# A change to a kernel

A Trainium2 kernel in raw Bass. Each change is traced through the code before it is run; then its result is given, and at the end why.

## The inputs

From the reference program:

~~~python
D_MODEL = 1024
BATCH = 1
SEQ = 1024
DEPTH = 1
A_W = D_MODEL // 2
CONV_A = 31
B_W = D_MODEL // 2
CONV_B = 3
C_HEADS = 8
C_HEAD_DIM = 64
C_W = C_HEADS * C_HEAD_DIM
Q_BLOCK = 128
M_HEADS = 4
M_HEAD_DIM = 64
M_W = M_HEADS * M_HEAD_DIM
MEM_LEN = 256
N_BRANCH = 4
ALPHA = (2.0 * DEPTH) ** 0.25
BETA = (8.0 * DEPTH) ** -0.25
LN_EPS = 1e-5
SPLITS = (
    2 * A_W, A_W,
    B_W, B_W, B_W, B_W,
    C_W, C_W, C_W, C_HEADS, C_W,
    M_W, M_W,
    N_BRANCH * D_MODEL,
)
IN_COLS = sum(SPLITS)
SPLIT_CUTS = tuple(int(c) for c in np.cumsum(SPLITS)[:-1])
kernel_name = 'hybrid_gated_conformer_shortconv_fox_memxattn'
_drawn_inputs = setup_inputs
def setup_inputs(seed: int = 0) -> dict:
    key = jax.random.key(seed)
    ks = jax.random.split(key, 20)
    f32 = jnp.float32
    nrm = lambda k, shape, scale: jax.random.normal(k, shape, f32) * scale
    return {
        'x': nrm(ks[0], (BATCH, SEQ, D_MODEL), 1.0),
        'mem': nrm(ks[1], (BATCH, MEM_LEN, D_MODEL), 1.0),
        'w_in': nrm(ks[2], (DEPTH, D_MODEL, IN_COLS), D_MODEL ** -0.5),
        'b_forget': jax.random.uniform(ks[3], (DEPTH, C_HEADS), f32, 1.0, 5.0),
        'conv_a_w': nrm(ks[4], (DEPTH, CONV_A, A_W), CONV_A ** -0.5),
        'conv_a_b': nrm(ks[5], (DEPTH, A_W), 0.02),
        'ln_a_g': 1.0 + nrm(ks[6], (DEPTH, A_W), 0.05),
        'ln_a_b': nrm(ks[7], (DEPTH, A_W), 0.02),
        'conv_b_w': nrm(ks[8], (DEPTH, CONV_B, B_W), CONV_B ** -0.5),
        'w_kv_mem': nrm(ks[9], (DEPTH, D_MODEL, 2 * M_W), D_MODEL ** -0.5),
        'mem_ln_g': 1.0 + nrm(ks[10], (D_MODEL,), 0.05),
        'mem_ln_b': nrm(ks[11], (D_MODEL,), 0.02),
        'p_a': nrm(ks[12], (DEPTH, A_W, D_MODEL), BETA * A_W ** -0.5),
        'p_b': nrm(ks[13], (DEPTH, B_W, D_MODEL), BETA * B_W ** -0.5),
        'p_c': nrm(ks[14], (DEPTH, C_W, D_MODEL), BETA * C_W ** -0.5),
        'p_m': nrm(ks[15], (DEPTH, M_W, D_MODEL), BETA * M_W ** -0.5),
        'w_out': nrm(ks[16], (DEPTH, D_MODEL, D_MODEL), BETA * D_MODEL ** -0.5),
        'ln_g': 1.0 + nrm(ks[17], (DEPTH, D_MODEL), 0.05),
        'ln_b': nrm(ks[18], (DEPTH, D_MODEL), 0.02),
    }
def setup_inputs(seed=0):
    import zlib
    import numpy as np
    out = dict(_drawn_inputs(seed))
    spreads = {}
    factors = {'mem': 5.878,
     'b_forget': 188.16,
     'conv_a_b': 64.0,
     'ln_a_g': 200.0,
     'ln_a_b': 200.0,
     'w_kv_mem': 5.636,
     'mem_ln_g': 8.0,
     'mem_ln_b': 22.44,
     'p_m': 5.514,
     'ln_b': 2.909,
     'conv_a_w': 2.865,
     'conv_b_w': 8.0,
     'p_b': 8.0,
     'p_c': 64.0}
    for name, (base, spread) in spreads.items():
        noise = np.random.default_rng([zlib.crc32(name.encode()), seed]).standard_normal(out[name].shape)
        drawn = base * np.exp(spread * noise) if base else spread * noise
        out[name] = __import__('jax').numpy.asarray(drawn.astype(out[name].dtype))
    for name, factor in factors.items():
        out[name] = (out[name] * factor).astype(out[name].dtype)
    return out
~~~

## The kernel

This version passes the check below. Parts that the changes do not touch are left out, as marked.

~~~python
from contextlib import ExitStack
import concourse.bass as bass
from concourse import mybir
F32 = mybir.dt.float32
F32R = mybir.dt.float32r
ACT = mybir.ActivationFunctionType
ALU = mybir.AluOpType
AX = mybir.AxisListType
P = 128
BIG = 1.0e30
def hybrid_mixer(nc, xT, x, mem, w_in, b_forget, conv_a_wT, conv_a_b, ln_a_g, ln_a_b, conv_b_wT,
                 w_kv_mem, mem_ln_g, mem_ln_b, p_a, p_b, p_c, p_m, w_out, ln_g, ln_b, out):
    D, T = xT.shape
    KT = D // P
    HALF = T // 2
    NT = T // P
    DT = D // P
# ... lines 18 to 25 left out
    M_W = w_kv_mem.shape[1] // 2
    M_HEADS = M_W // DH
    CT = A_W // P
    MP = M_W // P
# ... lines 30 to 32 left out
    assert A_W == B_W == C_W == CT * P and A_W & (A_W - 1) == 0 and CT == 4 and NT == 8 and MT == 2 and MP == 2
    assert KT == 8 and DT == 8
# ... lines 35 to 41 left out
    PAIRS = ([("a_v", 0), ("a_u", 0), ("a_v", 1), ("a_u", 1)]
             + [(name, i) for i in range(2) for name in ("b_c", "b_h", "b_gate", "b_b")]
             + [("g", i) for i in range(4 * DT // 2)] + [("a_gate", 0), ("a_gate", 1)])
# ... lines 45 to 64 left out
    S_M = S_C + 4 * CT
    S_P = S_M + 1
    BR_A, BR_B, BR_C, BR_M = 0, 1, 2, 3
    P_TILES = ([(BR_A, dt) for dt in range(DT)] + [(BR_B, dt) for dt in range(DT)] + [(BR_C, 0), (BR_C, 1)]
               + [(BR_M, dt) for dt in range(DT)] + [(BR_C, dt) for dt in range(2, DT)])
    S_END = S_P + len(P_TILES)
    TILE = {S_P + n: bd for n, bd in enumerate(P_TILES)}
    S_OF = {bd: s for s, bd in TILE.items()}
    IN_M = 2 * DT
    def p_k(s):
        return MP if TILE[s][0] == BR_M else CT
    OU = NT // 2
    OSEQ = [(u, p) for u in range(OU) for p in ORDER]
    NOQ = len(OSEQ)
    OSLOT = {up: j for j, up in enumerate(OSEQ)}
    O_RING = 5
    OUT_B = {1: 0, 5: 1, 6: 2, 2: 3, 7: 4, 3: 5, 4: 6}
    LAST_C = S_END - 2
    def half_no(s, h):
# ... lines 84 to 97 stand in the diff
    BASE = (nc.sbuf_base + 63) // 64 * 64
    KB = 1024
    def at_(name, shape, dt, off):
        return nc.alloc_sbuf_tensor_at(name, shape, dt, offset=BASE + off)
    KH = KT // 2
    xT_hi = at_("xT_hi", [P, 2, KT, HALF], F32R, 0)
    xT_lo = at_("xT_lo", [P, 2, KT, HALF], F32R, 32 * KB)
# ... lines 105 to 169 left out
    zm_raw = at_("zm_raw", [P, MP, T], F32, 104 * KB)
    zm_lo = at_("zm_lo", [P, MP, T], F32R, 104 * KB)
    zm_hi = at_("zm_hi", [P, MP, T], F32R, 144 * KB)
# ... lines 173 to 178 left out
    merged = at_("merged", [P, DT, T], F32, 32 * KB)
    gate_home = {s: (196, 200)[s % 2] for s in TILE}
    for dt in range(2, 6):
        gate_home[S_OF[BR_M, dt]] = 4 * dt - 8
    GATE_NO, loads = {}, {}
    for s in TILE:
# ... lines 185 to 235 left out
    g_dram = nc.dram_tensor("gate_scratch", [4 * DT, P, T], F32, kind="Internal").ap()
# ... lines 237 to 239 left out
    with ctx:
# ... lines 241 to 243 left out
        def bank(n):
            return pj[:, n, :] if n < 4 else pt[:, n - 4, :] if n < 6 else po[:, n - 6, :]
        def pt_bank(x):
            return (pt[:, 0, :], pt[:, 1, :], po[:, 1, :])[x % 3]
        def bank_x(u):
            return bank(3 * (u % 2))
        def bank_y(u):
            return bank(3 * (u % 2) + 1)
        def bank_z(u):
            return bank(3 * (u % 2) + 2)
# ... lines 254 to 312 left out
        s_add = sem("branch_added")
        s_addm = sem("memory_branch_added")
# ... lines 315 to 325 left out
        s_pjfree = sem("half_evacuated")
# ... lines 327 to 357 left out
        s_tlo = sem("pT_lo_made")
        s_pv = sem("pv_accumulated")
        s_osh = sem("o_half_shifted")
        s_oadd = sem("o_halves_added")
        s_zpre = sem("z_product_made")
        s_wor = sem("out_rows_loaded")
        s_ot = sem("out_block_sum_made")
# ... lines 365 to 368 left out
        s_obl = sem("out_block_lo_made")
# ... lines 370 to 391 left out
        UNITS = 2 * NT
# ... lines 393 to 397 left out
        TB_PAIR = 2 + 2 * TB_HEAD
# ... lines 399 to 402 left out
        PV_PAIR = 2 * (NT // 2)
        assert TB_PAIR % 2 == 0
        M_FILL = [(S_M, h, k, KT) for h in range(2) for k in range(KT)]
        M_FILL += [(s, h, k, CT) for s in range(S_P, S_P + IN_M) for h in range(2) for k in range(CT)]
# ... lines 407 to 419 left out
        def added(s):
            return (s_add, ADD_NO[s]) if s in ADD_NO else (s_addm, ADDM_NO[s])
# ... lines 422 to 427 left out
        def z_tiles(br):
            if br == BR_A:
                return [t[:, :] for t in za_hi], [t[:, :] for t in za_lo], 0
            if br == BR_B:
                return [zb_hi[:, k, :] for k in range(CT)], [zb_lo[:, k, :] for k in range(CT)], CT
            if br == BR_C:
                return [z_hi[:, k, :] for k in range(CT)], [z_lo[:, k, :] for k in range(CT)], 2 * CT
            return [zm_hi[:, k, :] for k in range(MP)], [zm_lo[:, k, :] for k in range(MP)], 3 * CT
# ... lines 436 to 442 left out
        def _(sp):
# ... lines 444 to 481 left out
            def store_z(u, home, z0, count):
                for n in range(2):
                    sp.wait_ge(s_zs, count + n + 1)
                    sp.dma_start(z_dram[z0 + n, :, :], slot[home][:, n, :]).then_inc(s_zst, 16)
            for u in range(NP - 2):
                load_pair(u + 2)
                name, i = PAIRS[u]
                if name == "b_b":
                    store_z(u, 3, CT + 2 * i, 2 * i)
                if name == "g":
# ... lines 492 to 509 stand in the diff
                if u == AG0 - 2:
                    sp.wait_ge(s_conv, CONV_OPS * CT)
                    sp.dma_start(wf_raw[:, :, :], w_in[:, col["f"]:col["f"] + HEADS].rearrange("(k p) c -> p k c", p=P)
                                 ).then_inc(s_wf, 16)
                    for t, src in ((memg[:, :], mem_ln_g), (memb[:, :], mem_ln_b),
                                   (bf[:, :], b_forget.rearrange("(h o) -> h o", o=1))):
                        sp.dma_start(t, src).then_inc(s_par, 16)
# ... lines 517 to 559 left out
            def load_p(s):
                br, dt = TILE[s]
                w = (p_a, p_b, p_c, p_m)[br]
                load_w(s, s % 2, w[:, dt * P:(dt + 1) * P].rearrange("(k p) c -> p k c", p=P), p_k(s))
            def load_gate(s):
                br, dt = TILE[s]
                home = gate_home[s]
                if home in (196, 200):
                    if s == S_P:
                        sp.wait_ge(s_pjfree, 2 * S_M)
                    elif s == S_P + 1:
                        sp.wait_ge(s_zpre, CT)
                    elif s == S_OF[BR_M, 6] or s == S_OF[BR_M, 7]:
                        sp.wait_ge(*added(S_OF[BR_M, (s - S_P) % 2]))
                    elif TILE[s - 2][0] == BR_A:
                        sp.wait_ge(s_pjfree, 2 * (s - 2) + 2)
                    else:
                        sp.wait_ge(*added(s - 2))
                    sp.dma_start(gate_at[home][:, :], g_dram[br * DT + dt, :, :]).then_inc(s_gl0[s % 2], 16)
                else:
                    sp.wait_ge(s_pj, 2 * S_OF[BR_B, DT - 1] + 2)
                    sp.dma_start(gate_at[home][:, :], g_dram[br * DT + dt, :, :]).then_inc(s_glx[home], 16)
            def load_out_block(n):
                if n in (0, 3, 5):
                    kh, nh = {0: (0, 0), 3: (1, 0), 5: (1, 1)}[n]
                    src = w_out[kh * HALF:(kh + 1) * HALF, nh * HALF:(nh + 1) * HALF].rearrange("(k p) n -> p k n", p=P)
                else:
                    src = t_dram[:, :, {1: 0, 4: 1, 6: 2, 2: 3}[n], :].rearrange("k p n -> p k n")
                sp.dma_start(ob_raw[n][:, :, :], src).then_inc(s_wo[n], 16)
            for i in range(2):
                sp.wait_ge(s_gst[i], 16 * len(GATE_PAIRS) // 2)
            for s in range(S_P, S_END + 2):
                if s < S_END:
                    load_p(s)
                if s - 2 >= S_P:
                    load_gate(s - 2)
                if s == S_P + 5:
# ... lines 597 to 620 stand in the diff
            for t in range(2):
                sp.dma_start(x_tok[:, t, :], x[t * P:(t + 1) * P, :]).then_inc(s_xtk[t], 16)
            sp.dma_start(lng_b[:, :], ln_g.partition_broadcast(P)).then_inc(s_lnp, 16)
            sp.dma_start(lnb_b[:, :], ln_b.partition_broadcast(P)).then_inc(s_lnp, 16)
            def store_tile(t):
                sp.wait_ge(s_yo, t + 1)
                sp.dma_start(out[t * P:(t + 1) * P, :], y_tok[:, t % 2, :]).then_inc(s_store[t % 2], 16)
# ... lines 628 to 641 left out
            if e < RING:
                return ring_hi[:, e, :, :], ring_lo[:, e, :, :]
            return first_hi[e - RING][:, :, :], first_lo[e - RING][:, :, :]
        def first_src(e):
            return w_pair[e // 2 % 2][:, KH:KT, e % 2 * P:(e % 2 + 1) * P]
        def first_rows(n):
            u, k = n % 2, n // 2
# ... lines 649 to 655 stand in the diff
            if p == 5:
                return o_s1[:, :, :]
            k0, n = {1: (0, 0), 6: (0, 0), 2: (KH, 0), 3: (KH, 0), 7: (0, 1), 4: (KH, 1)}[p]
            return merged[:, k0:k0 + KH, (2 * u + n) * P:(2 * u + n + 1) * P]
        O_SUM_NO = {(u, n): 4 * u + i + 1 for u in range(OU) for i, n in enumerate((1, 3, 2, 4))}
        def merged_sum(eng, ops, u, n):
            a11, a12, a21, a22, s1 = (out_src(u, p) for p in (1, 2, 7, 4, 5))
# ... lines 663 to 668 left out
            elif n == 3:
                eng.wait_ge(s_osum, O_SUM_NO[u, 1])
                dst, in0, in1, op = a21, a11, a21, ALU.subtract
            elif n == 2:
# ... lines 673 to 681 left out
        def _(pe):
# ... lines 683 to 689 left out
            def product(j):
                u, p = SEQ[j]
                if p == 1:
                    if u >= 4:
                        pe.wait_ge(s_xfree[u % 2], u // 2 - 1)
                    elif u == 2:
# ... lines 696 to 699 left out
                elif p == 2:
# ... lines 701 to 705 left out
                elif p == 5:
                    if u >= 4:
                        pe.wait_ge(s_sum, SUM_NO[u - 2, 3])
                    elif u == 2:
# ... lines 710 to 713 left out
                elif p == 6:
                    pe.wait_ge(s_copy, COPY_NO[u, 1])
                    dst = bank_x(u)
                elif p == 7:
                    pe.wait_ge(s_copy, COPY_NO[u, 6])
                    dst = bank_x(u)
                elif p == 3:
# ... lines 721 to 743 left out
            for _ in range(12):
                nc.tensor.matmul(bank(7), warm[:, 0:P], warm[:, :], start=True, stop=True)
            for k in range(KH):
                for part in range(3):
                    for g in range(4):
# ... lines 749 to 753 left out
                        nc.tensor.matmul(bank(g), w[:, g, k, :], x[:, 0, k, :], start=part == 0 and k == 0, stop=False)
            def first_half(g, q):
                h, e = g // 4, g % 4 + 4 * q
                w_h, w_l = first_w(e)
                for w, x, part in ((w_h, xT_hi, 0), (w_h, xT_lo, 1), (w_l, xT_hi, 2)):
                    for k in range(KH):
# ... lines 760 to 765 left out
                        mm = nc.tensor.matmul(bank(g), w[:, k, :], x[:, h, KH * q + k, :],
# ... lines 767 to 787 left out
            def k_steps(s, j, h, k0, k1, bank, nk=KT):
                for k in range(k0, k1):
# ... lines 790 to 793 left out
                    nc.tensor.matmul(pj[:, bank, :], w_hi[:, j % 2, k, :], hi, start=k == 0, stop=False)
                    nc.tensor.matmul(pj[:, bank, :], w_hi[:, j % 2, k, :], lo, start=False, stop=False)
                    mm = nc.tensor.matmul(pj[:, bank, :], w_lo[:, j % 2, k, :], hi, start=False, stop=k == nk - 1)
                if k1 == nk:
                    mm.then_inc(s_pj, 1)
            def p_steps(s, h, k0, k1, b):
                br, dt = TILE[s]
                hi, lo, z0 = z_tiles(br)
                nk = p_k(s)
                for k in range(k0, k1):
                    for e, piece in enumerate(pieces(nk)):
                        if h == 0 and k == piece.start:
                            pe.wait_ge(s_wlo, 2 * s + 1 + e)
                    if h == 0 and dt == 0:
                        pe.wait_ge(s_zl, z0 + k + 1)
                    nc.tensor.matmul(bank(b), w_hi[:, s % 2, k, :], hi[k][:, hs(h)], start=k == 0, stop=False)
                    nc.tensor.matmul(bank(b), w_hi[:, s % 2, k, :], lo[k][:, hs(h)], start=False, stop=False)
                    mm = nc.tensor.matmul(bank(b), w_lo[:, s % 2, k, :], hi[k][:, hs(h)], start=False,
                                          stop=k == nk - 1)
                if k1 == nk:
                    mm.then_inc(s_pj, 1)
            def stream_tile(s, j, back=3, halves=range(2)):
                for h in halves:
                    if back == 3:
                        pe.wait_ge(s_pjfree, 2 * s + h - 3)
                    elif back == 0 and h == 0:
                        pe.wait_ge(s_pjfree, 2 * s)
                    k_steps(s, j, h, 0, KT, 2 * (j % 2) + h)
            def stream_part(s, j, n0, n1):
                for n in range(n0, n1):
                    d, h, k = n // (2 * KT), n // KT % 2, n % KT
                    if k == 0:
                        pe.wait_ge(s_pjfree, 2 * (s + d) + h - 1)
                    k_steps(s + d, j + d, h, k, k + 1, h)
            def m_fill(n0, n1):
                for s, h, k, nk in M_FILL[n0:n1]:
                    if k == 0 and s == S_M:
                        pe.wait_ge(s_pjfree, 2 * s + h - 1)
                    elif k == 0 and s == S_M + 1 and h == 0:
                        pe.wait_ge(s_tlo, TB_PAIR * CT)
                    elif k == 0:
                        pe.wait_ge(s_pjfree, 2 * s + h - 2)
                    if s == S_M:
                        k_steps(s, s, h, k, k + 1, h)
                    else:
                        p_steps(s, h, k, k + 1, m_bank(s, h))
# ... lines 840 to 867 left out
            def turn(c, u):
# ... lines 869 to 871 left out
                for n, slots in enumerate(batches(i)):
                    x_ = TB_PAIR * c + tb_before(u) + n
                    if x_ >= 3:
                        pe.wait_ge(s_tlo, x_ - 2)
# ... lines 876 to 880 left out
            def weigh(c, n):
                a, top = n // (NT // 2), 2 * (n % (NT // 2)) + 1
                u = 2 * n + 1
                pe.wait_ge(s_tlo, TB_PAIR * c + tb_before(u) + len(batches(u % NT)))
                if c or n:
                    pe.wait_ge(s_oadd, PV_PAIR * c + n)
# ... lines 887 to 893 left out
            def turn_v(c):
                pe.wait_ge(s_pjfree, 8 * c + 4 if c else 6)
                for b in range(2):
                    if c:
                        pe.wait_ge(s_tlo, TB_PAIR * c + b - 1)
# ... lines 899 to 938 left out
            for c in range(MP):
# ... lines 940 to 960 left out
            pe.wait_ge(s_pjfree, 2)
# ... lines 962 to 965 left out
            pe.wait_ge(s_kvl, 2 * MP + MT)
            for c in range(CT):
                pair(c, c == CT - 1)
            TB, PV, UN = TB_PAIR * CT, PV_PAIR * CT, UNITS * CT
# ... lines 970 to 981 left out
            def mweigh(g):
                pe.wait_ge(s_tlo, TB + 2 * g + 2)
                pe.wait_ge(s_oadd, PV + 2 * g)
# ... lines 985 to 996 left out
            for w in range(2 * NT):
                m_fill(PER * w, PER * w + 5)
                pe.wait_ge(s_pn, UN // 2 + w + 1)
                pe.wait_ge(s_tlo, TB + w - 1)
# ... lines 1001 to 1005 left out
                if w % 2 == 0 and w:
                    mweigh(w // 2 - 1)
                if w + 2 < 2 * NT:
                    mscores(w + 2)
            for s in range(S_P + IN_M, LAST_C):
                for h in range(2):
                    if s == S_P + IN_M:
# ... lines 1013 to 1038 stand in the diff
                elif p == 2:
                    if u == 3:
                        pe.wait_ge(s_yk, 3)
                elif p == 7:
                    pe.wait_ge(s_ocp, 3 * u + 3)
                elif p == 3:
                    pe.wait_ge(s_ocp, 3 * u + 2)
                else:
# ... lines 1047 to 1053 stand in the diff
                    hi, lo = ob_hi[OUT_B[p]][:, k, :], ob_lo[OUT_B[p]][:, k, :]
                    nc.tensor.matmul(dst, w_h, hi, start=k == 0 and p in (1, 2, 5), stop=False, skip_group_check=True)
                    nc.tensor.matmul(dst, w_h, lo, start=False, stop=False, skip_group_check=True)
                    mm = nc.tensor.matmul(dst, w_l, hi, start=False, stop=k == KH - 1, skip_group_check=True)
                mm.then_inc(s_out_pj, 1)
            for j in range(NOQ):
                out_product(j)
# ... lines 1061 to 1070 left out
        def _(act):
# ... lines 1072 to 1155 left out
            def first_tanh(g):
                act.wait_ge(s_grp, g + 1)
                nc.scalar.activation(slot[0][:, g % 2, g // 4 * HALF:(g // 4 + 1) * HALF], bank(g), ACT.Tanh,
# ... lines 1159 to 1245 left out
            def evac_half(s, bank, h, func, scale, dst=xt):
                act.wait_ge(s_pj, 2 * s + h + 1)
                if h == 0:
                    act.wait_ge(s_pjfree, 2 * s)
                nc.scalar.activation(dst[:, h * HALF:(h + 1) * HALF], pj[:, bank, :], func, scale=scale).then_inc(s_xt, 1)
# ... lines 1251 to 1281 left out
            for c in range(MP):
# ... lines 1283 to 1289 left out
            for m in range(MT):
                act.wait_ge(s_kv, MP + m + 1)
                nc.scalar.activation(vm_stack[:, m, :, 0, :],
                                     pt[:, m, 0:M_W].rearrange("p (h d) -> p h d", d=DH), ACT.Copy).then_inc(s_kvh, 1)
            def raw_half(s, h, dst, scale):
                act.wait_ge(s_pj, 2 * s + h + 1)
                nc.scalar.activation(dst[:, h * HALF:(h + 1) * HALF], pj[:, h, :], ACT.Copy,
                                     scale=scale).then_inc(s_pjfree, 1)
            def out_shift(a, n, count, first=False):
                b, o = DH * a, DH * (1 - a)
                act.wait_ge(s_pv, count + 1)
                if not first:
                    act.wait_ge(s_oadd, count)
# ... lines 1303 to 1327 left out
            def pair(c, last):
                s = 4 * c
                for k in range(UNITS):
# ... lines 1331 to 1347 left out
                    for a, kq, kk in ((0, 9, 10), (1, 14, 15)):
                        if k == kq:
                            act.wait_ge(s_s, UNITS * c + NT * (a + 1))
                            act.wait_ge(s_pjfree, 8 * c + 8)
                            q_hi(a, q_raw, q_stack)
                        if k == kk and not last:
                            act.wait_ge(s_pjfree, 8 * c + 10)
# ... lines 1355 to 1373 left out
            act.wait_ge(s_pjfree, 2)
            q_hi(0, q_raw, q_stack)
            act.wait_ge(s_pjfree, 4)
# ... lines 1377 to 1384 left out
            TB, PV, UN = TB_PAIR * CT, PV_PAIR * CT, UNITS * CT
            def mexp(w):
                act.wait_ge(s_sp, UN + w + 1)
                if w >= 2:
                    act.wait_ge(s_tb, TB + w - 1)
# ... lines 1390 to 1394 left out
            def mturned_hi(w):
                act.wait_ge(s_tb, TB + w + 1)
                if w % 2 == 0:
                    act.wait_ge(s_pv, PV + w)
# ... lines 1399 to 1401 left out
            out_shift(1, UNITS // 2 - 1, PV - 1)
            act.wait_ge(s_zld, 16 * CT)
            act.wait_ge(s_pv, PV)
            def m_shift(g):
                act.wait_ge(s_pv, PV + 2 * g + 2)
                act.wait_ge(s_oadd, PV + 2 * g)
# ... lines 1408 to 1415 left out
            for w in range(2 * NT):
# ... lines 1417 to 1422 left out
                for s in M_SPLITS.get(w, ()):
                    split_w(s // 2, s % 2, p_k(s))
# ... lines 1425 to 1438 left out
                if w in (11, 12):
                    if w == 11:
                        act.wait_ge(s_zpre, CT)
                        act.wait_ge(s_pj, 2 * S_OF[BR_A, DT - 1] + 2)
                    for k in (2 * w - 22, 2 * w - 21):
                        nc.scalar.activation(z_hi[:, k, :], z_raw[:, k, :], ACT.Copy).then_inc(s_zh, 1)
                if w == 13:
                    act.wait_ge(s_zpre, CT + 1)
                    nc.scalar.activation(zm_hi[:, 0, :], zm_raw[:, 0, :], ACT.Copy).then_inc(s_zh, 1)
            mturned_hi(2 * NT - 1)
            m_shift(NT - 1)
            act.wait_ge(s_zpre, CT + MP)
            nc.scalar.activation(zm_hi[:, 1, :], zm_raw[:, 1, :], ACT.Copy).then_inc(s_zh, 1)
            def out_block_hi(n):
# ... lines 1453 to 1469 stand in the diff
                    nc.scalar.activation(block_bank(n, k), ob_raw[n][:, k, :], ACT.Copy, scale=0.5).then_inc(s_obc, 1)
            def out_ring_hi(j):
                u, p = OSEQ[j]
                if j >= O_RING:
                    act.wait_ge(s_out_pj, j - O_RING + 1)
                elif j == 3:
                    act.wait_ge(s_pj, 2 * S_END)
                if p in SUM_IN:
                    act.wait_ge(s_osum, O_SUM_NO[u, SUM_IN[p]])
                elif j == 0:
                    act.wait_ge(s_add, ADD_NO[S_OF[BR_C, 3]])
                    act.wait_ge(s_wlo, 2 * S_END)
# ... lines 1482 to 1485 left out
                act.wait_ge(s_out_pj, OSLOT[u, p] + 1)
                if u:
                    act.wait_ge(s_pre, 3 * (u - 1) + {1: 1, 5: 2, 6: 3}[p])
                nc.scalar.activation(o_cp[p][:, :], out_bank(u, p), ACT.Copy).then_inc(s_ocp, 1)
            def out_std(t):
                act.wait_ge(s_mvr, t + 1)
                nc.scalar.activation(rstd[:, t % 2:t % 2 + 1], mv[:, t % 2, 1:2], ACT.Sqrt,
# ... lines 1493 to 1506 stand in the diff
                        out_copy(u, p)
                    if u and p == 5:
# ... lines 1509 to 1517 stand in the diff
        @block.gpsimd
        def _(pool):
            def lo_make(j):
                u, p = SEQ[j]
                pool.wait_ge(s_rhi, j + 1)
                nc.gpsimd.tensor_tensor(ring_lo[:, j % RING, :, :], w_src(u, p), ring_hi[:, j % RING, :, :],
                                        ALU.subtract).then_inc(s_rlo, 1)
            def s_make(u, n):
# ... lines 1526 to 1533 left out
                elif n == 3:
                    pool.wait_ge(s_sadd, S_NO[u, 1])
                    dst, in0, in1, op = a21, a11, a21, ALU.subtract
                elif n == 2:
# ... lines 1538 to 1625 left out
            def z_product(c):
                pool.wait_ge(s_oadd, PV_PAIR * (c + 1))
                pool.wait_ge(s_pjfree, 8 * c + 14)
                nc.gpsimd.tensor_tensor(z_raw[:, c, :], z_raw[:, c, :], sg[:, :], ALU.mult).then_inc(s_zpre, 1)
            normalise(0, 0)
            normalise(0, 1)
            for c in range(CT):
                pair(c, c == CT - 1)
            z_product(CT - 1)
            def add_back(s):
                br, dt = TILE[s]
                pool.wait_ge(s_pjfree, 2 * s + 2)
                if br == BR_C and dt >= 2:
                    pool.wait_ge(*added(S_OF[BR_M, dt]))
                elif br in (BR_C, BR_M):
                    pool.wait_ge(s_add, ADD_NO[S_OF[BR_C if br == BR_M and dt < 2 else BR_B, dt]])
                nc.gpsimd.tensor_tensor(merged[:, dt, :], merged[:, dt, :], gate_at[gate_home[s]][:, :],
                                        ALU.add).then_inc(s_add, 1)
            for s in range(S_P, S_END + 2):
                if s < S_END:
                    split_w(s, s, p_k(s))
                if s - 2 in ADD_NO:
                    add_back(s - 2)
            def out_lo(j):
                pool.wait_ge(s_orh, j + 1)
                nc.gpsimd.tensor_tensor(o_ring_lo[j % O_RING][:, :, :], out_src(*OSEQ[j]), o_ring_hi[j % O_RING][:, :, :],
# ... lines 1652 to 1663 left out
        def _(dve):
# ... lines 1665 to 1672 left out
            def result(u, p):
# ... lines 1674 to 1691 left out
                elif p == 7:
# ... lines 1693 to 1701 left out
            def glu_part(u, part):
# ... lines 1703 to 1709 left out
                elif part == 1:
# ... lines 1711 to 1718 left out
            def block_sum(k, n):
                b11, b12, b21, b22 = (ob_rows[k % 2][:, q // 2, q % 2 * HALF:(q % 2 + 1) * HALF] for q in range(4))
                if n == 0:
                    dve.wait_ge(s_wor, 64 * (k // 2 + 1))
                else:
                    dve.wait_ge(s_ot, 4 * k + n)
                dst, in0, in1 = ((b11, b12, b11), (b12, b22, b12), (b22, b22, b11), (b21, b21, b22))[n]
                nc.vector.tensor_tensor(dst, in0, in1, ALU.subtract).then_inc(s_ot, 1)
            def conv_op(ct, k):
# ... lines 1728 to 1732 left out
                elif k < CONV_OPS - 2:
# ... lines 1734 to 1738 left out
            def silu_gate(u, part):
# ... lines 1740 to 1746 left out
                elif part == 1:
# ... lines 1748 to 1786 left out
            def first_glu(g):
# ... lines 1788 to 1790 left out
                nc.vector.scalar_tensor_tensor(out=glu[:, g % 2, PAD_A + h * HALF:PAD_A + (h + 1) * HALF],
                                               in0=slot[0][:, g % 2, h * HALF:(h + 1) * HALF], scalar=1.0, in1=bank(g),
# ... lines 1793 to 1803 left out
            for u in range(2, NP):
                name, pair_i = PAIRS[u]
                before = PAIRS[u - 1][0]
                for i, p in enumerate(ORDER):
# ... lines 1808 to 1852 left out
                                                       ).then_inc(s_zs, 1)
                    if name == "b_b" and p == 4:
                        dve.wait_ge(s_prod, j + 1)
                        nc.vector.tensor_tensor(slot[3][:, 1, 0:HALF], bank_x(u), slot[1][:, 1, 0:HALF],
                                                ALU.mult).then_inc(s_xfree[1], 1)
                        dve.wait_ge(s_xfree[1], u // 2)
                        dve.wait_ge(s_xfree[0], u // 2)
# ... lines 1860 to 1868 stand in the diff
                            conv_op(n // CONV_OPS, n % CONV_OPS)
                    if (u, i) in ((16, 0), (20, 0), (AG0 - 4, 0)):
                        ct = (u - 12) // 4
                        dve.wait_ge(s_conv, CONV_OPS * (ct + 1))
                        dve.wait_ge(s_ots, 16 * KH)
                        if ct > 1:
                            dve.wait_ge(s_lsum, ct - 1)
# ... lines 1876 to 1928 left out
            def raw_evac(s, j, dst, scale=None):
                for h in range(2):
                    dve.wait_ge(s_pj, 2 * s + h + 1)
                    if scale is None:
                        nc.vector.tensor_copy(dst[:, hs(h)], pj[:, 2 * (j % 2) + h, :]).then_inc(s_pjfree, 1)
                    else:
                        nc.vector.tensor_scalar(dst[:, hs(h)], pj[:, 2 * (j % 2) + h, :], scale, None,
                                                ALU.mult).then_inc(s_pjfree, 1)
# ... lines 1937 to 1993 left out
            def out_add(a, n, dst, count):
                b = DH * a
                dve.wait_ge(s_osh, count + 1)
                nc.vector.tensor_tensor(dst[b:b + DH], po[b:b + DH, 0, 0:2 * P], otmp[b:b + DH, :],
                                        ALU.add).then_inc(s_oadd, 1)
            def gate_half(h, dst, xt_count, tanh=xt):
                dve.wait_ge(s_xt, xt_count + h + 1)
                nc.vector.scalar_tensor_tensor(out=dst[:, hs(h)], in0=tanh[:, hs(h)], scalar=1.0, in1=pj[:, h, :],
                                               op0=ALU.add, op1=ALU.mult).then_inc(s_pjfree, 1)
            def q_lo(a, src, dst, count):
                b, o = DH * a, DH * (1 - a)
                dve.wait_ge(s_stkh, count)
                nc.vector.tensor_tensor(dst[o:o + DH, a, :], src[b:b + DH, :], dst[b:b + DH, a, :],
                                        ALU.subtract).then_inc(s_stkl, 1)
            def k_lo(a, half, count):
                b, r = DH * a, DH * (a ^ half)
                dve.wait_ge(s_stkh, count)
# ... lines 2011 to 2042 left out
            def turned_lo(c, u):
                i = u % NT
                for n, slots in enumerate(batches(i)):
                    dve.wait_ge(s_thi, TB_PAIR * c + tb_before(u) + n + 1)
                    q = slice((i % 2) * P, (i % 2 + 1) * P)
                    nc.vector.tensor_tensor(
                        pT_lo[:, slots[0]:slots[-1] + 1, q],
                        pt_bank(TB_PAIR * c + tb_before(u) + n)[:, 0:len(slots) * P].rearrange("p (k q) -> p k q", q=P),
                        pT_hi[:, slots[0]:slots[-1] + 1, q], ALU.subtract).then_inc(s_tlo, 1)
            def pair(c, last):
# ... lines 2053 to 2056 left out
                for k in range(1, UNITS):
# ... lines 2058 to 2060 left out
                    if k == 1:
                        for b in range(2):
                            dve.wait_ge(s_thi, TB_PAIR * c + b + 2)
                            nc.vector.tensor_tensor(v_stack[:, :, 4 * b:4 * b + 4, 1, :].rearrange("p a k d -> p k a d"),
                                                    pt_bank(TB_PAIR * c + 1 + b).rearrange("p (k a d) -> p k a d", k=4, a=2),
                                                    v_stack[:, :, 4 * b:4 * b + 4, 0, :].rearrange("p a k d -> p k a d"),
                                                    ALU.subtract).then_inc(s_tlo, 1)
# ... lines 2068 to 2106 left out
            for m in range(MT):
                dve.wait_ge(s_kvh, 2 * MP + m + 1)
# ... lines 2109 to 2116 left out
            TB, PV, UN = TB_PAIR * CT, PV_PAIR * CT, UNITS * CT
# ... lines 2118 to 2132 left out
            def mturned_lo(w):
                dve.wait_ge(s_thi, TB + w + 1)
                q = slice((w % 2) * P, (w % 2 + 1) * P)
                nc.vector.tensor_tensor(pT_lo[:, 0:2 * MT, q], pt[:, w % 2, :].rearrange("p (k q) -> p k q", q=P),
                                        pT_hi[:, 0:2 * MT, q], ALU.subtract).then_inc(s_tlo, 1)
            def mout(g):
                m, g2 = g // (NT // 2), g % (NT // 2)
                dve.wait_ge(s_osh, PV + 2 * g + 2)
                for a in range(2):
                    b = DH * a
                    nc.vector.tensor_tensor(zm_raw[b:b + DH, m, g2 * 2 * P:(g2 + 1) * 2 * P],
                                            po[b:b + DH, 0, a * 2 * P:(a + 1) * 2 * P], otmp[b:b + DH, :],
                                            ALU.add).then_inc(s_oadd, 1)
            def mgate(m, gate):
                dve.wait_ge(s_oadd, PV + NT * (m + 1))
                nc.vector.scalar_tensor_tensor(out=zm_raw[:, m, :], in0=zm_raw[:, m, :], scalar=0.5, in1=gate[:, :],
                                               op0=ALU.mult, op1=ALU.mult).then_inc(s_zpre, 1)
            def p_half(s, h, b):
                br, dt = TILE[s]
                gate = gate_at[gate_home[s]][:, hs(h)]
                dve.wait_ge(s_pj, half_no(s, h))
                if gate_home[s] in (196, 200):
                    dve.wait_ge(s_gl0[s % 2], 16 * GATE_NO[s])
                else:
                    dve.wait_ge(s_glx[gate_home[s]], 16)
                dst = merged[:, dt, hs(h)] if br == BR_A else gate
                nc.vector.scalar_tensor_tensor(out=dst, in0=gate, scalar=1.0, in1=bank(b), op0=ALU.add,
                                               op1=ALU.mult).then_inc(s_pjfree, 1)
                if br == BR_M and dt % 2 == 0:
                    dve.wait_ge(s_pjfree, 2 * s + h + 1)
                    dve.wait_ge(s_add, ADD_NO[S_OF[BR_C if dt < 2 else BR_B, dt]])
                    nc.vector.tensor_tensor(merged[:, dt, hs(h)], merged[:, dt, hs(h)], gate, ALU.add).then_inc(s_addm, 1)
                if s >= LAST_C:
                    dve.wait_ge(s_pjfree, half_no(s, h))
                    dve.wait_ge(*added(S_OF[BR_M, dt]))
                    nc.vector.tensor_tensor(merged[:, dt, hs(h)], merged[:, dt, hs(h)], gate, ALU.add).then_inc(s_addc, 1)
            def za_rest(k):
                dve.wait_ge(s_zh, k + 1)
                nc.vector.tensor_tensor(za_lo[k][:, :], za_raw[k][:, :], za_hi[k][:, :], ALU.subtract).then_inc(s_zl, 1)
            def out_block_lo(n):
                dve.wait_ge(s_obh, n + 1)
                for k in range(KH):
                    dve.wait_ge(s_obc, KH * n + k + 1)
                    nc.vector.tensor_tensor(ob_lo[n][:, k, :], block_bank(n, k), ob_hi[n][:, k, :],
                                            ALU.subtract).then_inc(s_obl, 1)
            mmax(0)
            mnormalise(0)
            out_add(1, UNITS // 2 - 1, z_raw[:, CT - 1, T - 2 * P:T], PV - 1)
            for w in range(2 * NT + 1):
# ... lines 2182 to 2194 left out
                for s, h in P_ENDS.get(w, ()):
                    p_half(s, h, m_bank(s, h))
# ... lines 2197 to 2208 left out
                    nc.vector.tensor_tensor(zm_lo[:, 0, :], zm_raw[:, 0, :], zm_hi[:, 0, :], ALU.subtract).then_inc(s_zl, 1)
                if w % 2 == 0 and w:
                    mout(w // 2 - 1)
                if w == NT + 1:
                    mgate(0, v_raw)
            mgate(1, g_raw)
            dve.wait_ge(s_zh, 3 * CT + 2)
# ... lines 2216 to 2232 stand in the diff
                dve.wait_ge(s_ocp, 3 * u + {1: 1, 5: 2, 6: 3}[p])
                v = x_tok[:, q, hs(h)]
                nc.vector.scalar_tensor_tensor(out=v, in0=v, scalar=ALPHA, in1=o_cp[p][:, :], op0=ALU.mult,
                                               op1=ALU.add).then_inc(s_pre, 1)
            def out_result(u, p):
                n, q, h = {2: (1, 0, 0), 7: (2, 1, 1), 3: (3, 0, 1), 4: (4, 1, 0)}[p]
                if u:
# ... lines 2240 to 2253 left out
            def out_norm(t):
# ... lines 2255 to 2259 left out
                                               in1=lng_b[:, :], op0=ALU.subtract, op1=ALU.mult).then_inc(s_t1, 1)
                dve.wait_ge(s_osd, t + 1)
                nc.vector.reciprocal(rinv[:, q, 0:1], rstd[:, q:q + 1]).then_inc(s_ors, 1)
                dve.wait_ge(s_ors, t + 1)
                dve.wait_ge(s_t1, t + 1)
                for part in ((hs(0), hs(1)) if t == NT - 1 else (slice(0, D),)):
                    nc.vector.scalar_tensor_tensor(out=y_tok[:, q, part], in0=y_tok[:, q, part], scalar=rinv[:, q, 0:1],
# ... lines 2267 to 2272 stand in the diff
                out_mean(2 * u)
                if u < OU - 1:
                    out_norm(2 * u)
                    out_result(u, 4)
                    out_mean(2 * u + 1)
                    out_norm(2 * u + 1)
            out_norm(NT - 2)
# ... lines 2280 to 2306 left out
~~~

## The check

Each version is built for the chip and then run in the instruction-level simulator with its race detector on. The run must end, and the outputs must be finite and agree with the reference within bounds. A version can fail by a data race, a semaphore race, a deadlock, NaN or inf, wrong values, a read of memory that it has not written, or a refusal by the build. The simulator fills memory that was never written with NaN and refuses most reads of bytes that still belong to an earlier tile.

## Change 1, to the kernel above

~~~diff
--- before.py
+++ after.py
@@ -84,14 +84,14 @@
         return 2 * s + h + 1 if s < LAST_C else 2 * LAST_C + 2 * h + s - LAST_C + 1
     CONV_UNITS, at = {}, 0
     for u in range(4, AG0 - 4):
-        count = (8, 8, 8, 8, 8, 8, 6, 6, 16, 16, 14, 14, 16, 16, 14, 14, 16, 16, 14, 14)[u - 4]
+        count = (4, 12, 8, 8, 8, 8, 6, 6, 16, 16, 14, 14, 16, 16, 14, 14, 16, 16, 14, 14)[u - 4]
         CONV_UNITS[u] = (at, count)
         at += count
     CONV_OPS = 2 * (CONV_A - 1)
     assert at == CONV_OPS * CT
     ADD_NO, ADDM_NO = {}, {}
     for s, (br, dt) in TILE.items():
-        if br == BR_B or br == BR_C and s < LAST_C or br == BR_M and dt % 2:
+        if br == BR_B or br == BR_C and s < LAST_C:
             ADD_NO[s] = len(ADD_NO) + 1
         elif br == BR_M:
             ADDM_NO[s] = 2 * (len(ADDM_NO) + 1)
@@ -492,18 +492,18 @@
                     sp.wait_ge(s_tanh, TANH_NO[u, 4])
                     sp.dma_start(g_dram[2 * i:2 * i + 2, :, :].rearrange("n p t -> p n t"),
                                  slot[u % 2][:, :, :]).then_inc(s_gst[u % 2], 16)
-                if u == 4 or u == 5:
-                    sp.wait_ge(s_ot, 8 * (u - 3))
-                    for k in range(2 * u - 8, 2 * u - 6):
+                if u == 3 or u == 4:
+                    sp.wait_ge(s_ot, 8 * (u - 2))
+                    for k in range(2 * u - 6, 2 * u - 4):
                         sp.dma_start(t_dram[k, :, :, :], ob_rows[k % 2][:, :, :].rearrange("p a (b c) -> p (a b) c", b=2)
                                      ).then_inc(s_ots, 16)
-                if u == 2 or u == 4:
+                if u == 2 or u == 3:
                     if u == 2:
                         sp.wait_ge(s_grp, 8)
                         sp.wait_ge(s_xbl, 12)
                     else:
                         sp.wait_ge(s_ots, 32)
-                    for k in range(u - 2, u):
+                    for k in range(2 * u - 4, 2 * u - 2):
                         for n in range(2):
                             sp.dma_start(ob_rows[k % 2][:, n, :], w_out[(k + KH * n) * P:(k + KH * n + 1) * P, :]
                                          ).then_inc(s_wor, 16)
@@ -597,24 +597,19 @@
                     sp.wait_ge(s_pj, 2 * S_M + 2)
                     for k in range(CT):
                         sp.dma_start(zb_raw[:, k, :], z_dram[CT + k, :, :]).then_inc(s_zcd, 16)
-                if s == S_OF[BR_M, 5]:
+                if s == S_OF[BR_M, 1]:
                     sp.wait_ge(s_tlo, TB_PAIR * CT + 2 * NT)
                     sp.wait_ge(s_pv, PV_PAIR * CT + 2 * NT)
                     sp.wait_ge(s_zpre, CT + MP)
                     load_out_block(0)
+                if s in (S_OF[BR_M, 3], S_OF[BR_M, 5]):
+                    load_out_block((s - S_OF[BR_M, 1]) // 2)
                 if s == S_OF[BR_C, 2]:
-                    load_out_block(1)
-                if s == S_OF[BR_C, 4]:
-                    load_out_block(2)
+                    sp.wait_ge(*added(S_OF[BR_M, 5]))
+                    load_out_block(3)
+                if s in (S_OF[BR_C, 3], S_OF[BR_C, 5]):
+                    load_out_block(4 + (s - S_OF[BR_C, 3]) // 2)
                 if s == S_OF[BR_C, 6]:
-                    sp.wait_ge(s_addm, ADDM_NO[S_OF[BR_M, 4]])
-                    sp.wait_ge(s_add, ADD_NO[S_OF[BR_M, 5]])
-                    load_out_block(3)
-                if s == S_OF[BR_C, 7]:
-                    load_out_block(4)
-                if s == S_END:
-                    load_out_block(5)
-                if s == S_END + 1:
                     sp.wait_ge(s_pj, 2 * S_OF[BR_M, DT - 1] + 2)
                     load_out_block(6)
             sp.wait_ge(s_pj, 2 * S_END)
@@ -649,7 +644,11 @@
             return (ring_hi[:, 2 * u:2 * u + 2, k, :], ring_lo[:, 2 * u:2 * u + 2, k, :],
                     w_pair[u][:, k, :].rearrange("p (n c) -> p n c", n=2))
         def block_bank(n, k):
-            return bank(4 + k if n < 4 else 2 + k % 2)
+            return bank(4 + k if n < 6 else 2 + k % 2)
+        HALF_0 = 2 * (S_P + IN_M)
+        def branch_bank(s, h):
+            n = half_no(s, h) - 1 - HALF_0
+            return (4, 5, 6, 7, 2, 3, 0, 1)[(n - 4) % 8] if 4 <= n < 20 else (2, 3, 0, 1)[n % 4]
         def out_bank(u, p):
             return bank((4 + 3 * u + {1: 0, 6: 0, 7: 0, 4: 0, 2: 1, 5: 2, 3: 2}[p]) % 8)
         def out_src(u, p):
@@ -1013,26 +1012,32 @@
                         pe.wait_ge(s_e, UN + 2 * NT)
                     elif s == S_P + IN_M + 1:
                         pe.wait_ge(s_pjfree, 2 * s - 2)
+                    elif s == S_P + IN_M + 2:
+                        pe.wait_ge(s_tlo, TB + 2 * NT)
+                    elif s == S_P + IN_M + 3:
+                        pe.wait_ge(s_oadd, PV + 2 * NT)
+                    elif TILE[s][0] == BR_M:
+                        pe.wait_ge(s_pjfree, half_no(s, h) - 8)
                     else:
-                        pe.wait_ge(s_pjfree, 2 * s + h - 3)
-                    p_steps(s, h, 0, p_k(s), 2 * ((s + 1) % 2) + h)
+                        pe.wait_ge(s_pjfree, half_no(s, h) - 4)
+                    p_steps(s, h, 0, p_k(s), branch_bank(s, h))
                     if s == S_P + IN_M and h == 0:
                         mweigh(NT - 1)
             for h in range(2):
                 for s in range(LAST_C, S_END):
-                    pe.wait_ge(s_pjfree, 2 * s + h - 3)
-                    p_steps(s, h, 0, CT, 2 * ((s + 1) % 2) + h)
+                    pe.wait_ge(s_pjfree, half_no(s, h) - 4)
+                    p_steps(s, h, 0, CT, branch_bank(s, h))
             def out_product(j):
                 u, p = OSEQ[j]
                 if p == 1:
                     if u == 2:
                         pe.wait_ge(s_obl, KH * 7)
+                    elif u == 1:
+                        pe.wait_ge(s_pjfree, 2 * S_END)
                     elif u == 3:
                         pe.wait_ge(s_yk, 1)
                 elif p == 5:
-                    if u == 1:
-                        pe.wait_ge(s_pjfree, 2 * S_END)
-                    elif u >= 2:
+                    if u >= 2:
                         pe.wait_ge(s_yk, 4 * (u - 1))
                 elif p == 6:
                     pe.wait_ge(s_ocp, 3 * u + 1)
@@ -1047,7 +1052,7 @@
                     pe.wait_ge(s_yk, 4 * u + 2)
                 pe.wait_ge(s_orl, j + 1)
                 if u == 0:
-                    pe.wait_ge(s_obl, max(16, KH * (OUT_B[p] + 1)))
+                    pe.wait_ge(s_obl, KH * (7 if p == 4 else 6))
                 dst = out_bank(u, p)
                 for k in range(KH):
                     w_h, w_l = o_ring_hi[j % O_RING][:, k, :], o_ring_lo[j % O_RING][:, k, :]
@@ -1453,17 +1458,16 @@
                 act.wait_ge(s_wo[n], 16)
                 if n == OUT_B[3]:
                     act.wait_ge(s_pj, 2 * S_OF[BR_M, DT - 1] + 2)
-                elif n == OUT_B[4]:
+                elif n == 6:
                     act.wait_ge(s_pj, 2 * S_END)
                 nc.scalar.activation(ob_hi[n][:, :, :], ob_raw[n][:, :, :], ACT.Copy, scale=0.5).then_inc(s_obh, 1)
             def out_block_copy(n):
                 for k in range(KH):
                     if n == 0:
-                        act.wait_ge(s_zpre, CT + MP)
-                        act.wait_ge(s_pjfree, 2 * S_OF[BR_B, DT - 1] + 2)
-                    elif n < 4:
+                        act.wait_ge(s_pjfree, HALF_0 + 16)
+                    elif n < 6:
                         act.wait_ge(s_obl, KH * (n - 1) + k + 1)
-                    elif n == 4 and k < 2:
+                    elif k < 2:
                         act.wait_ge(s_pjfree, 2 * S_END)
                     else:
                         act.wait_ge(s_obl, KH * n + k - 1)
@@ -1493,14 +1497,18 @@
                                      bias=eps[:, 0:1]).then_inc(s_osd, 1)
             for s in range(S_P + IN_M + 2, S_END):
                 split_w(s // 2, s % 2, p_k(s))
-                if S_END - 5 <= s:
-                    out_block_hi(s - (S_END - 5))
-                if S_END - 5 <= s < S_END - 1:
-                    out_block_copy(s - (S_END - 5))
+                if s in (S_OF[BR_M, 5], S_OF[BR_M, 7]):
+                    out_block_hi((s - S_OF[BR_M, 5]) // 2)
+                n = s - S_OF[BR_C, 2]
+                if n in (0, 2, 3, 4, 5):
+                    out_block_copy(max(n - 1, 0))
+                if n in (1, 2, 3, 5):
+                    out_block_hi({1: 2, 2: 3, 3: 4, 5: 5}[n])
             for j in range(O_RING):
                 out_ring_hi(j)
-                if j == 2:
-                    out_block_copy(4)
+                if j == 0:
+                    out_block_copy(5)
+            out_block_hi(6)
             for u in range(OU):
                 for p in ORDER:
                     if p in (1, 5, 6):
@@ -1509,9 +1517,8 @@
                         out_std(2 * u - 1)
                     if OSLOT[u, p] + O_RING < NOQ:
                         out_ring_hi(OSLOT[u, p] + O_RING)
-                    if u == 0 and p in (5, 6):
-                        out_block_hi(p)
-                        out_block_copy(p)
+                    if (u, p) == (0, 5):
+                        out_block_copy(6)
                     if p == 4:
                         out_std(2 * u)
             out_std(NT - 1)
@@ -1860,9 +1867,9 @@
                         nc.vector.scalar_tensor_tensor(out=slot[3][:, 1, :], in0=slot[3][:, 1, :], scalar=0.5,
                                                        in1=slot[0][:, 1, :], op0=ALU.mult, op1=ALU.mult
                                                        ).then_inc(s_zs, 1)
-                    if u in (3, 5) and 2 <= i < 6:
-                        for n in range(2):
-                            block_sum(u - 3 + (i - 2) // 2, i % 2 * 2 + n)
+                    if u in (3, 4) and i < 3:
+                        for n in range(3 * i, min(3 * i + 3, 8)):
+                            block_sum(2 * (u - 3) + n // 4, n % 4)
                     if u in CONV_UNITS:
                         first, count = CONV_UNITS[u]
                         for n in range(first + count * i // 7, first + count * (i + 1) // 7):
@@ -2216,17 +2223,16 @@
             nc.vector.tensor_tensor(zm_lo[:, 1, :], zm_raw[:, 1, :], zm_hi[:, 1, :], ALU.subtract).then_inc(s_zl, 1)
             for s in range(S_P + IN_M, LAST_C):
                 for h in range(2):
-                    p_half(s, h, 2 * ((s + 1) % 2) + h)
-                if s >= S_OF[BR_C, 2]:
-                    out_block_lo(s - S_OF[BR_C, 2])
+                    p_half(s, h, branch_bank(s, h))
+                if s >= S_OF[BR_C, 2] - 1:
+                    out_block_lo(s - S_OF[BR_C, 2] + 1)
             for h in range(2):
                 for s in range(LAST_C, S_END):
-                    p_half(s, h, 2 * ((s + 1) % 2) + h)
+                    p_half(s, h, branch_bank(s, h))
                 if h == 0:
                     for n in (1, 3, 2):
                         merged_sum(dve, nc.vector, 0, n)
-            for n in range(4, 7):
-                out_block_lo(n)
+                    out_block_lo(5)
             def with_copy(u, p):
                 q, h = {1: (0, 0), 5: (1, 1), 6: (0, 1)}[p]
                 dve.wait_ge(s_xtk[q], 16 * (u + 1))
@@ -2267,6 +2273,8 @@
                                                    in1=lnb_b[:, part], op0=ALU.mult, op1=ALU.add).then_inc(s_yo, 1)
             for u in range(OU):
                 for p in (1, 5, 6):
+                    if (u, p) == (0, 6):
+                        out_block_lo(6)
                     with_copy(u, p)
                 for p in (2, 7, 3):
                     out_result(u, p)
~~~

### Trace

1. The hunks, in order.
 - `CONV_UNITS`: counts for u=4,5 go from 8,8 to 4,12.
 - `ADD_NO`: odd `BR_M` tiles fall to the `elif`, so they are numbered in `ADDM_NO`.
 - SP first phase: `t_dram` stores move to u=3,4; `ob_rows` loads move to u=2,3 with k in pairs.
 - SP branch phase: `load_out_block(0..6)` are issued earlier, with a new `added(S_OF[BR_M, 5])` wait.
 - `block_bank` uses banks 4..7 for n<6; `branch_bank` is new.
 - PE: waits and banks for tiles from `S_P + IN_M`; `s_obl` thresholds.
 - ACT: order of `out_block_hi`/`out_block_copy`.
 - DVE: `block_sum` moves to u=3,4; `branch_bank` in `p_half`; `out_block_lo` placement.

2. Convolution counts. 4+12 = 16 = 8+8, so `at` from u=6 on is unchanged and the assertion `at == CONV_OPS * CT` still holds. The first unit now runs ops 0..3 and the second 4..15. The order of operations is the same.

3. Block sums. Does the new pace leave a wait short? SP at u=2 loads k=0,1: four DMAs of 16, so `s_wor` = 64. DVE at u=3 runs n in 0..2, 3..5, 6..7, giving k=0 sums 0..3 and k=1 sums 0..3; each k waits for 64. `s_ot` reaches 8, SP at u=3 waits for 8, stores k=0,1, waits for `s_ots` 32, then loads k=2,3 (`s_wor` 128). DVE at u=4 waits for 128 and brings `s_ot` to 16, which SP waits for at u=4. The cycle closes in order. Row slots `k % 2` are reloaded only after the stores.

4. Banks. `HALF_0` is the half count before C0. C0 gets n=0,1 on banks 2,3; C1 gets 0,1; M0 4,5; M1 6,7; M2 2,3; M3 0,1; M4 4,5; M5 6,7; M6 2,3; M7 (n=18,19) 0,1; C2 (n=20,21) 2,3; C3 0,1; C4 and C5 alternate; then C6/C7 halves take 2,3 and 0,1.
 Does each reuse wait far enough? M2 h0 waits `half_no - 8` = `HALF_0 + 1`, meaning C0 h0 is evacuated, the last user of bank 2. M4 h0 (n=12) waits for n=4, its bank-4 predecessor. M6 (n=16) waits for n=8. C2 (n=20) waits n-4=16, the bank-2 user. C6 h0 (n=28) waits for n=24.
 M0 on banks 4,5 waits for the last `s_tlo`, after the turned scores are read. M1 on 6,7 waits for the last `s_oadd`, which follows the ACT shift. Both hold.

5. Block copies. `block_bank(0..5, k)` is banks 4..7, and copy 0 waits for `s_pjfree >= HALF_0 + 16`, meaning M5's halves (n=14,15) are read. That covers the last use of banks 4..7 by branches. Later copies wait for `s_obl` of the preceding block per k. Block 6 uses banks 2,3 for k=0,1 after `2 * S_END`, then waits on its own lo values. Nothing collides here. The addresses of `ob_raw` and `ob_hi` stand in left-out lines.

6. Add numbering. `P_TILES` has `BR_M` dt 0..7. With the changed test, all eight reach `ADDM_NO[s] = 2 * (len(ADDM_NO) + 1)`, so the values are 2, 4, 6, 8, 10, 12, 14, 16. Before, only the four even ones were numbered: 2, 4, 6, 8. Who increments `s_addm`? The printed code in `p_half` is `if br == BR_M and dt % 2 == 0:` followed by `tensor_tensor(merged..., gate, ALU.add).then_inc(s_addm, 1)`. The diff does not touch this line. Dt 0, 2, 4, 6 with two halves each give 8 increments in total.

7. Who adds the odd tiles? The Pool loop does `if s - 2 in ADD_NO: add_back(s - 2)`. Odd `BR_M` tiles are no longer in `ADD_NO`, so Pool skips them; DVE skips them by `dt % 2 == 0`. No printed line adds M1, M3, M5 or M7 to `merged`, and none raises `s_addm` past 8.

8. Waits on the new numbers, in SP order. `load_gate(S_OF[BR_M, 6])` waits `added(M0)` = 2 and `load_gate(S_OF[BR_M, 7])` waits `added(M1)` = 4. Four is reached after M0 and M2, which DVE runs after M1's `p_half`; M2's add follows a wait on `s_pjfree` covering M1, so M1's gate buffer is not overwritten early.
 At `s == S_OF[BR_C, 2]` SP meets `sp.wait_ge(*added(S_OF[BR_M, 5]))`, that is `s_addm >= 12`. The maximum is 8. SP stops there for ever.

9. Is the stop escaped elsewhere? After that wait SP still owes the loads of w tiles C3..C7, the gates from M7 on, and out blocks 3..6. DVE on M7 waits `s_gl0` for a gate never loaded; PE and ACT then starve, and no output row is stored. Pool independently waits `added(S_OF[BR_M, 4])` = 10 for C4's add, also unreachable. Could a missed wait make a race first? The `s_add` numbers are renumbered consistently, since Pool follows the same dictionary in tile order: B tiles 1..8, C0 9, C1 10, then C2..C5 11..14. The earlier loads of blocks 1 and 2 land in addresses left out, and no printed line shows them overlapping live bytes.

10. Weighing. Convolution, block sums and banks close. The count of `s_addm`, 8 increments against a wait of 12 on SP, fails on every schedule, before any output is written. The missing odd additions would give wrong values only if the run ended, which it does not. The forecast is a run that stops on semaphore waits; a race from the earlier block loads is only a remote possibility.

Verdict before the run: it deadlocks (chance of passing: 2 in 100).

### Result

The version deadlocked.

~~~text
DeadlockException: Deadlock detected!
simulate(): machine quiescent with 10 timeline(s) still parked — deadlock:
  Core 0: SP is stuck at I-559 (DMACopy, kernel.py:588): memory_branch_added (Sem173) is 8 and must be >= 12. Everything found on this core that adds to it has run; DVE I-13502 (TensorTensor, kernel.py:2171) is the last in program order.
  Core 0: ACT is stuck at I-9527 (EventSemaphore, just before kernel.py:1157): w_raw_loaded1 (Sem182) is 368 and must be >= 384. SP I-561 (DMACopy, kernel.py:446) would add 16, but comes 1 instruction after I-559, where SP is stuck; 2 more instructions would add to it.
  Core 0: PE is stuck at I-6899 (EventSemaphore, just before kernel.py:808): half_evacuated (Sem186) is 90 and must be >= 91. DVE I-13505 (TensorScalarPtr, kernel.py:2166) would add 1, but DVE is stuck at it; 13 more instructions would add to it.
  Core 0: DVE is stuck at I-13505 (TensorScalarPtr, kernel.py:2166): gate_loaded1 (Sem167) is 160 and must be >= 176. SP I-563 (DMACopy, kernel.py:578) would add 16, but comes 2 instructions after I-559, where SP is stuck; 3 more instructions would add to it.
  Core 0: PL is stuck at I-10937 (TensorT
~~~

## Trying a fix

Steps 6 to 8 found it: `memory_branch_added` is 8, SP needs 12 for `added(S_OF[BR_M, 5])`. Change 1 moved odd tiles into `ADDM_NO`, but `p_half` still tests `dt % 2 == 0`. DVE must add every `BR_M` tile; lowering the wait would leave additions missing.

~~~diff
--- before.py
+++ after.py
@@ -2166,5 +2166,5 @@
                 nc.vector.scalar_tensor_tensor(out=dst, in0=gate, scalar=1.0, in1=bank(b), op0=ALU.add,
                                                op1=ALU.mult).then_inc(s_pjfree, 1)
-                if br == BR_M and dt % 2 == 0:
+                if br == BR_M:
                     dve.wait_ge(s_pjfree, 2 * s + h + 1)
                     dve.wait_ge(s_add, ADD_NO[S_OF[BR_C if dt < 2 else BR_B, dt]])
~~~

Eight tiles of two halves raise `s_addm` to 16, matching `ADDM_NO`; M5 reaches 12 before SP needs gate M7. M1 newly waits for C1's addition, which Pool makes without needing M1's sum. The other odd tiles wait only for `BR_B` additions. The remaining risk is in the later, still unexecuted part: block loads 3 to 6 over left-out addresses, the moved block copies and bank reuse. The printed order closes, so passing is likely. Chance of passing: 86 in 100.

The patched version passed the check.

The pass confirms that `s_addm` reaches its waits and that block loads 3 to 6 and the new banks run clean in the simulator; the patched version was not run on a chip. The patch cures the fault and gives up nothing of the change. "DVE must add every `BR_M` tile" is too strong: `add_back` keeps a `BR_M` arm, so Pool could add odd tiles if numbered in `ADD_NO`. The `BR_M` case of that arm is now dead code.

## Why change 1 failed

The rule is from the code: a wait needs increments that add up to its number, and each tile that is to be added to `merged` needs exactly one engine that adds it. Before the change `br == BR_M and dt % 2` in the `ADD_NO` test and `dt % 2 == 0` in `p_half` divided the `BR_M` tiles between Pool and DVE. A chip would hang too, because no instruction in the program supplies the missing increments; the Trainium skill page on debugging hangs lists unsatisfiable semaphore waits as a cause (not run).

The trace in hindsight. The forecast of a deadlock was right, and steps 6 to 8 decided it; their counts hold. Step 8 is wrong in one point: it claims SP order but puts `load_gate(S_OF[BR_M, 7])` before the wait for 12. SP calls `load_gate(s - 2)`, so that gate comes at `s == S_OF[BR_C, 3]`, after the wait at `S_OF[BR_C, 2]`, and SP never reaches it. Step 9 also holds where it says that the gates still owed start at M7, where DVE stands. Pool's later wait for 10 is unreachable as stated, although Pool needs C4 evacuated before it gets there. The second fault named, the missing odd additions, is real in the failing version and absent from the patched version. Steps 5 and 9 left addresses open, as those lines are left out; the patched version keeps the same early block loads and passes, which settles that doubt for the simulator only.

To carry over. When a change moves work from one engine's numbered list to another's, check that the condition on the engine that should now do the work matches the numbering, and count the semaphore's total increments against the largest wait.
